# A change to a kernel

A Trainium2 kernel in Tile. Each change is traced through the code before it is run; then its result is given, and at the end why.

## The inputs

From the reference program:

~~~python
D_MODEL = 1024
BATCH = 1
SEQ = 1024
DEPTH = 1
N_META = 16
BLOCK = 128
WINDOW = 128
HEAD_DIM = 64
A_HEADS = D_MODEL // 256
A_V_DIM = 2 * HEAD_DIM
A_WIDTH = A_HEADS * A_V_DIM
B_HEADS = D_MODEL // 128
B_KV_HEADS = max(1, B_HEADS // 4)
B_GROUP = B_HEADS // B_KV_HEADS
B_WIDTH = B_HEADS * HEAD_DIM
D_FF = -(-8 * D_MODEL // (3 * 256)) * 256
EPS = 1e-6
QA_W = A_HEADS * 2 * HEAD_DIM
KA_W = A_HEADS * 2 * HEAD_DIM
VA_W = A_WIDTH
QB_W = B_WIDTH
KB_W = B_KV_HEADS * HEAD_DIM
VB_W = B_KV_HEADS * HEAD_DIM
GATE_W = D_MODEL
PROJ_W = QA_W + KA_W + VA_W + QB_W + KB_W + VB_W + 2 * GATE_W
kernel_name = "hybrid_diffattn_swa_gated_encoder"
_drawn_inputs = setup_inputs
def setup_inputs(seed: int = 0) -> dict:
    key = jax.random.key(seed)
    ks = jax.random.split(key, 20)
    def w(k, shape, fan_in):
        return jax.random.normal(k, shape, jnp.float32) * (fan_in ** -0.5)
    def gain(k, shape):
        return 1.0 + 0.02 * jax.random.normal(k, shape, jnp.float32)
    return {
        "x": jax.random.normal(ks[0], (BATCH, SEQ, D_MODEL), jnp.float32),
        "meta_tokens": jax.random.normal(ks[1], (N_META, D_MODEL), jnp.float32),
        "norm_mix": gain(ks[2], (DEPTH, D_MODEL)),
        "w_in": w(ks[3], (DEPTH, D_MODEL, PROJ_W), D_MODEL),
        "lambda_q1": 0.1 * jax.random.normal(ks[4], (DEPTH, HEAD_DIM), jnp.float32),
        "lambda_k1": 0.1 * jax.random.normal(ks[5], (DEPTH, HEAD_DIM), jnp.float32),
        "lambda_q2": 0.1 * jax.random.normal(ks[6], (DEPTH, HEAD_DIM), jnp.float32),
        "lambda_k2": 0.1 * jax.random.normal(ks[7], (DEPTH, HEAD_DIM), jnp.float32),
        "subln_gain": gain(ks[8], (DEPTH, A_V_DIM)),
        "sink_logits": 0.5 * jax.random.normal(ks[9], (DEPTH, B_HEADS), jnp.float32),
        "w_branch_a": w(ks[10], (DEPTH, A_WIDTH, D_MODEL), A_WIDTH),
        "w_branch_b": w(ks[11], (DEPTH, B_WIDTH, D_MODEL), B_WIDTH),
        "w_out": w(ks[12], (DEPTH, D_MODEL, D_MODEL), D_MODEL),
        "norm_ffn": gain(ks[13], (DEPTH, D_MODEL)),
        "w_ff_gate": w(ks[14], (DEPTH, D_MODEL, D_FF), D_MODEL),
        "w_ff_up": w(ks[15], (DEPTH, D_MODEL, D_FF), D_MODEL),
        "w_ff_down": w(ks[16], (DEPTH, D_FF, D_MODEL), D_FF),
        "norm_final": gain(ks[17], (D_MODEL,)),
    }
def setup_inputs(seed=0):
    import zlib
    import numpy as np
    out = dict(_drawn_inputs(seed))
    spreads = {}
    factors = {'norm_mix': 3.231,
     'lambda_k1': 3.904,
     'lambda_q2': 4.143,
     'subln_gain': 6.242,
     'sink_logits': 64.0,
     'norm_ffn': 3.974,
     'norm_final': 8.264}
    for name, (base, spread) in spreads.items():
        noise = np.random.default_rng([zlib.crc32(name.encode()), seed]).standard_normal(out[name].shape)
        drawn = base * np.exp(spread * noise) if base else spread * noise
        out[name] = __import__('jax').numpy.asarray(drawn.astype(out[name].dtype))
    for name, factor in factors.items():
        out[name] = (out[name] * factor).astype(out[name].dtype)
    return out
~~~

## The kernel

This version passes the check below. Parts that the changes do not touch are left out, as marked.

~~~python
from contextlib import ExitStack
from itertools import chain
import concourse.bass as bass
import concourse.tile as tile
from concourse import mybir
from concourse.masks import make_identity
from concourse._compat import with_exitstack
F32 = mybir.dt.float32
F32R = mybir.dt.float32r
BF16 = mybir.dt.bfloat16
I32 = mybir.dt.int32
AF = mybir.ActivationFunctionType
ALU = mybir.AluOpType
AX = mybir.AxisListType
PSUM = bass.MemoryType.PSUM
DRAM = bass.MemoryType.DRAM
P = 128
S = 1024
D = 1024
NM = 16
L = S + NM
DC = D // P
NT = S // P
HD = 64
AH = 4
BH = 8
BG = 2
FF = 2816
NF = FF // P
EPS = 1e-6
LAMBDA_INIT = 0.2
FAR = 1e32
SC = 5
N_WAIT = 3
PP2 = 2
COMBINE_POOL = (0, 1, 2, 3)
SLOTS = "sgsgsngsgsgstntnt"
SLOTS_LAST = "sgsgsngsgsstntnt"
S_BUFS = (2, 2)
AT_BUFS = 2
G_BUFS = 3
HOLD = 36
GT_BUFS = 4
WB_BUFS = 7
G_HEAD = 10
G_FIRST = 30
QK_BUFS = 3
W_BUFS = 2
X_BUFS = 2
T_LAG = 1
V_AT = 2
E_STEPS = 1
OP_BUFS = 8
RING_RAW = 5
PAD = 96
P_BUFS = 10
S_TMP = 2
C_BUFS = 16
STAGGER = 3
LAST_V = 6
NJ = NF // 2
SCHED = dict(schedule_with_timeline_sim=True)
C_QA, C_KA, C_VA, C_QB, C_KB, C_VB, C_GA, C_GB = 0, 512, 1024, 1536, 2048, 2176, 2304, 3328
@with_exitstack
def encoder_block(ctx: ExitStack, tc: tile.TileContext, x, meta, norm_mix, w_in, lq1, lk1, lq2, lk2,
# ... lines 66 to 71 left out
    def f32(ap):
        return ap.bitcast(F32)
    def pool(name, side="left", space=None, bufs=1):
        kw = {} if space is None else {"space": space}
        if space is not DRAM:
            kw["reuse_waits"] = "tile"
        cm = tc.tile_pool(name=name, bufs=bufs, side=side, **kw)
        p = cm.__enter__()
        return p, lambda: cm.__exit__(None, None, None)
# ... lines 81 to 83 left out
    def bank(p, tag, name, bufs):
        return p.tile([P, 512], F32, tag=tag, name=name, bufs=bufs)
    qa_d = [dram.tile([2, P, S], F32, name=f"qa_d{h}") for h in range(AH)]
    ka_d = [dram.tile([2, P, L], F32, name=f"ka_d{h}") for h in range(AH)]
    va_d = [dram.tile([P, 2, 9, P], F32, name=f"va_d{h}") for h in range(AH)]
    g_d = [dram.tile([P, S], F32, name=f"g_d{i}") for i in range(16)]
    ya_d = [dram.tile([P, S], F32, name=f"ya_d{h}") for h in range(4)]
    yb_d = [dram.tile([P, S], F32, name=f"yb_d{h}") for h in range(4)]
    ident = const.tile([P, P], F32, name="ident")
    make_identity(nc, ident)
    ones = const.tile([P, 1], F32, name="ones")
    nc.gpsimd.memset(ones, 1.0)
    neg_half = const.tile([P, 4], F32, name="neg_half")
    nc.gpsimd.memset(neg_half, -0.5)
    def split(hi, lo, src, lo_eng):
        nc.scalar.activation(hi, src, AF.Copy)
        lo_eng.tensor_tensor(lo, src, f32(hi), ALU.subtract)
    def rstd_of(ss, n, parts, name):
        r = small.tile([P, 1], F32, tag="rstd", name=name)
        nc.gpsimd.tensor_scalar(r[:parts], ss, 1.0 / n, EPS, ALU.mult, ALU.add)
        nc.gpsimd.tensor_tensor(r[:parts], r[:parts], neg_half[:parts, 0:1], ALU.pow)
        return r
    def row(p, src, n, name):
        t = p.tile([P, n], F32, name=name, bufs=1)
        nc.sync.dma_start(t, src.broadcast_to([P, n]))
        return t
    def normed(p, src, parts, gain, name, tag="xn", bufs=2, on_pool=False):
        xn = p.tile([P, D], F32, tag=tag, name=f"xn_{name}", bufs=bufs)
        ss = small.tile([P, 1], F32, tag="ss", name=f"ss_{name}")
        nc.scalar.activation(xn[:parts], src, AF.Square, accum_out=ss[:parts])
        r = rstd_of(ss[:parts], D, parts, f"rstd_{name}")
        if on_pool:
            nc.gpsimd.tensor_scalar(xn[:parts], src, r[:parts], 1.0, ALU.mult, ALU.mult)
            nc.gpsimd.tensor_tensor(xn[:parts], xn[:parts], gain[:parts], ALU.mult)
        else:
            nc.vector.scalar_tensor_tensor(xn[:parts], src, r[:parts], gain[:parts], ALU.mult, ALU.mult)
        return xn
    def transposed(pp, xn, parts, hi, lo, at, name):
        for b in range(2):
            pt = pp(f"ptn_{name}_{b}").rearrange("p (c t) -> p c t", c=4)
            for c in range(4):
                k = 4 * b + c
                nc.tensor.transpose(pt[:, c, :parts], xn[:parts, k * P:(k + 1) * P], ident[:parts, :parts])
            h = hi[:, 4 * b:4 * b + 4, at:at + parts]
            nc.scalar.activation(h, pt[:, :, :parts], AF.Copy)
            nc.vector.tensor_tensor(lo[:, 4 * b:4 * b + 4, at:at + parts], pt[:, :, :parts], f32(h), ALU.subtract)
    acon, close_acon = pool("acon", "right")
    hpool, close_hpool = pool("hpool", "right")
# ... lines 132 to 135 left out
    def pp_bank(name):
        return bank(psum1, "pp", name, 3 if psum1 is not psum2 else PP2)
    hT_hi = hpool.tile([P, DC, L], F32R, name="hT_hi")
    hT_lo = hpool.tile([P, DC, L], F32R, name="hT_lo")
    Q_CHUNKS = [(0, 512), (512, 512)]
    A_CHUNKS = [(0, 352), (352, 352), (704, 336)]
    KB_CHUNKS = [(0, 256), (256, 256), (512, 256), (768, 272)]
    QB_CHUNKS = [(0, 256), (256, 256), (512, 256), (768, 256)]
    K_CHUNKS = [(0, 384), (384, 384), (768, 272)]
    queue = []
    def prep(col, name, p=None, lo_eng=None):
        w = wpool.tile([P, DC, P], F32, tag="w", name=f"w_{name}", bufs=2)
        nc.sync.dma_start(w, w_in[:, col:col + P].rearrange("(c p) n -> p c n", p=P))
        p, bufs = (p, 1) if p else (wpool, W_BUFS)
        wh = p.tile([P, DC, P], F32R, tag="wh", name=f"wh_{name}", bufs=bufs)
        wl = p.tile([P, DC, P], F32R, tag="wl", name=f"wl_{name}", bufs=bufs)
        split(wh, wl, w, lo_eng or nc.gpsimd)
        return wh, wl
    order = [C_KB, C_QB, C_VB]
    for h in range(AH):
        order += [C_QA + h * P, C_VA + h * P, C_KA + h * P]
# ... lines 157 to 160 left out
    def ensure(n):
        while order and len(prepped) < n:
            col = order.pop(0)
            prepped[col] = prep(col, f"c{col}", lo_eng=nc.vector if col == C_QB else None)
    turning_v = []
    def project_steps(col, chunks, name, evac):
        wh, wl = prepped.pop(col)
        terms = [(wh, hT_hi), (wh, hT_lo), (wl, hT_hi)]
        for at, n in chunks:
            ps = pp_bank(f"pp_{name}_{at}")
            for c in range(DC):
                for i, (a, b) in enumerate(terms):
                    nc.tensor.matmul(ps[:, :n], a[:, c, :], b[:, c, at:at + n],
                                     start=(c == 0 and i == 0), stop=(c == DC - 1 and i == 2))
                if c == DC - 1:
                    evac(ps[:, :n], at, n)
                yield
    def project(col, chunks, name, evac):
        ensure(1)
        for i, _ in enumerate(project_steps(col, chunks, name, evac)):
            if i % DC == V_AT and turning_v:
                next(turning_v[0], None)
        ensure(W_BUFS - 1)
    def evac_split(scale, consume):
        def run(ps, at, n):
            st = stage.tile([P, 2, 512], F32R, tag="qk", name="qk_stage", bufs=QK_BUFS)
            hi, lo = st[:, 0, :n], st[:, 1, :n]
            if scale is None:
                nc.scalar.activation(hi, ps, AF.Copy)
                nc.vector.tensor_tensor(lo, ps, f32(hi), ALU.subtract)
            else:
                nc.scalar.activation(hi, ps, AF.Copy, scale=scale)
                nc.vector.scalar_tensor_tensor(lo, ps, scale, f32(hi), ALU.mult, ALU.subtract)
            consume(f32(st), at, n)
        return run
    def project_v(col, name, evac):
        vt = bpool.tile([P, L + NM], F32, tag="vt", name=f"vt_{name}", bufs=1)
        project(col, K_CHUNKS, name, lambda ps, at, n: nc.scalar.copy(vt[:, at:at + n], ps))
        nc.vector.tensor_copy(vt[:, L:L + NM], vt[:, S:L])
        def turn():
            for b in range(3):
                nb = 4 if b < 2 else 1
                kp = P if b < 2 else 2 * NM
                pt = pp_bank(f"pv_{name}_{b}").rearrange("p (c t) -> p c t", c=4)
                for i in range(nb):
                    k = 4 * b + i
                    nc.tensor.transpose(pt[:kp, i, :], vt[:, k * P:k * P + kp], ident)
                evac(pt[:kp, :nb, :], 4 * b, nb, kp)
                yield
        turning_v[:] = [turn()]
    def flush_v():
        for g in turning_v:
            for _ in g:
                pass
    bpool, close_bpool = pool("bpool")
    kb = [bpool.tile([P, 2, NT, 144], F32R, name=f"kb{g}") for g in range(BG)]
    vb = [bpool.tile([P, 9, P], F32R, name=f"vb{g}") for g in range(BG)]
    mds = [bpool.tile([P, 4, P], F32, name=f"bmd{i}") for i in range(2)]
    for i in range(2):
        nc.gpsimd.memset(f32(vb[i])[:, 8, :], 0.0)
        nc.gpsimd.memset(mds[i], 0.0)
    def kb_consume(st, at, n):
        b0, nb = at // P, n // P
        for g in range(BG):
            rows = slice(64 * g, 64 * g + 64)
            for hl in range(2):
                for var, dst in ((0, slice(64 * hl, 64 * hl + 64)), (1, slice(64 - 64 * hl, 128 - 64 * hl))):
                    nc.sync.dma_start(f32(kb[g])[dst, var, b0:b0 + nb, 0:P],
                                      st[rows, hl, :nb * P].rearrange("p (b k) -> p b k", k=P))
                    if n % P:
                        nc.sync.dma_start(f32(kb[g])[dst, var, :, P:144],
                                          st[rows, hl, nb * P:n].unsqueeze(1).broadcast_to([64, NT, NM]))
    def vb_evac(pt, k0, nb, kp):
        for g in range(BG):
            src = pt[:, :, 64 * g:64 * g + 64]
            hi = vb[g][:kp, k0:k0 + nb, 0:64]
            lo = vb[g][:kp, k0:k0 + nb, 64:128]
            nc.scalar.activation(hi, src, AF.Copy)
            nc.vector.tensor_tensor(lo, src, f32(hi), ALU.subtract)
    def new_qb(g):
        return bpool.tile([P, 4, S], F32R, tag="qb", name=f"qb{g}", bufs=1)
    def qb_steps(g, qb, jj):
        j = 2 * g + jj
        def consume(st, at, n):
            for par in range(2):
                for hl in range(2):
                    nc.sync.dma_start(f32(qb)[64 * hl:64 * hl + 64, 2 * jj + par, at:at + n],
                                      st[64 * par:64 * par + 64, hl, :n])
        return project_steps(C_QB + j * P, QB_CHUNKS if j < 2 else Q_CHUNKS, f"qb{j}", evac_split(qbs[:, j:j + 1], consume))
    def project_qb(g, qb):
        for jj in range(2):
            ensure(1)
            for _ in qb_steps(g, qb, jj):
                pass
            ensure(W_BUFS - 1)
    def attend_b(g, t, qb):
        nm = f"{g}_{t}"
        b0, b1 = max(t - 1, 0), min(t + 2, NT)
        nb = b1 - b0
        W = nb * 144
        j0 = b0 - t + 1
        tb = tbx[:, j0:j0 + nb, :].rearrange("p j k -> p (j k)")
        st = bpool.tile([P, 4, 432], F32, tag="bs", name=f"bs_{nm}", bufs=2)
        mn = small.tile([P, 4], F32, tag="bmn", name=f"bmn_{nm}")
        dn = small.tile([P, 4], F32, tag="bdn", name=f"bdn_{nm}")
        es = small.tile([P, 4], F32, tag="bes", name=f"bes_{nm}")
        hs = slice(4 * g, 4 * g + 4)
        for r in range(4):
            ps = bank(psum1, "bs", f"bps_{nm}_{r}", 2)
            for v in range(2):
                nc.tensor.matmul(ps[:, :W], qb[:, r, t * P:(t + 1) * P],
                                 kb[g][:, v, b0:b1, :].rearrange("p b k -> p (b k)"), start=(v == 0), stop=(v == 1))
            nc.vector.tensor_tensor_reduce(st[:, r, :W], ps[:, :W], tb, 2.0 ** -(4 * g + r + 1), nsink[:, 4 * g + r:4 * g + r + 1],
                                           ALU.add, ALU.min, mn[:, r:r + 1])
        nc.vector.tensor_tensor(es, mn, sinkb[:, hs], ALU.add)
        for r in range(4):
            nc.scalar.activation(st[:, r, :W], st[:, r, :W], AF.Exp, bias=mn[:, r:r + 1], scale=-1.0,
                                 accum_out=dn[:, r:r + 1])
        nc.scalar.activation(es, es, AF.Exp)
        nc.vector.tensor_tensor(dn, dn, es, ALU.add)
        nc.vector.reciprocal(dn, dn)
        for r in range(4):
            nc.gpsimd.tensor_scalar(st[:, r, :W], st[:, r, :W], dn[:, r:r + 1], 1.0, ALU.mult, ALU.mult)
        md = mds[t % 2]
        own = (t - b0) * 144 + P
        nc.gpsimd.tensor_copy(md[:, :, 0:2 * NM].rearrange("p r (a k) -> p r a k", a=2),
                              st[:, :, own:own + NM].unsqueeze(2).broadcast_to([P, 4, 2, NM]))
        def finish():
            py = bank(psum1, "by", f"bpy_{nm}", 1)
            blocks = [(k, P, (k - b0) * 144) for k in range(b0, b1)] + [(8, P, (t - b0) * 144 + P)]
            for k, kp, o in blocks:
                pt = bank(psum1, "bt", f"bpt_{nm}_{k}", 2).rearrange("p (r t) -> p r t", r=4)
                for r in range(4):
                    nc.tensor.transpose(pt[:kp, r, :], st[:, r, o:o + P] if k < 8 else md[:, r], ident)
                tr = bpool.tile([P, 2, 4, P], F32R, tag="btr", name=f"btr_{nm}_{k}", bufs=4)
                nc.scalar.activation(tr[:kp, 0], pt[:kp], AF.Copy)
                lo = tr[:, 1] if k < 8 else tr[:NM, 0]
                nc.vector.tensor_tensor(lo, pt[:lo.shape[0]], f32(tr[:lo.shape[0], 0]), ALU.subtract)
                for hl in range(2 if k < 8 else 1):
                    nc.tensor.matmul(py, vb[g][:kp, k, :], tr[:kp, hl].rearrange("p r t -> p (r t)"),
                                     start=(k == b0 and hl == 0), stop=(k == 8))
            y1 = bpool.tile([64, 512], F32, tag="by1", name=f"by1_{nm}", bufs=2)
            nc.scalar.copy(y1, py[64:128])
            nc.vector.tensor_tensor(y1, py[0:64], y1, ALU.add)
            for jj in range(2):
                for par in range(2):
                    r = 2 * jj + par
                    nc.sync.dma_start(yb_d[2 * g + jj][64 * par:64 * par + 64, t * P:(t + 1) * P],
                                      y1[:, r * P:(r + 1) * P])
        return finish
    qb = new_qb(0)
    qbs = acon.tile([P, 4], F32, name="qbs")
    for j in range(4):
        nc.gpsimd.memset(qbs[0:64, j:j + 1], -(2.0 ** (2 * j - 2)))
        nc.gpsimd.memset(qbs[64:128, j:j + 1], -(2.0 ** (2 * j - 1)))
    gmix = bpool.tile([P, D], F32, tag="bys", name="gmix", bufs=1)
    xts, xns, done, early = {}, {}, [], []
    def load_x(t):
        xts[t] = bpool.tile([P, D], F32, tag="btr", name=f"x_{t}", bufs=4)
        if t < NT:
            nc.sync.dma_start(xts[t], x[t * P:(t + 1) * P, :])
        else:
            nc.sync.dma_start(xts[t][:NM], meta)
    def norm_x(t):
        parts = P if t < NT else NM
        i = len(done)
        done.append(t)
        tag, bufs = ("vt", 1) if i % 3 == 2 else ("bs", 2)
        xns[t] = normed(bpool, xts.pop(t)[:parts], parts, gmix, f"a{t}", tag=tag, bufs=bufs)
    def turn_x(t):
        parts = P if t < NT else NM
        transposed(lambda name: bank(psum1, ("bt", "bs")[t % 2], name, 2), xns.pop(t), parts, hT_hi, hT_lo, t * P, f"a{t}")
    def advance(n):
        while n > 0 and early:
            g, left = early[0]
            next(g)
            n -= 1
            if left == 1:
                early.pop(0)
            else:
                early[0] = (g, left - 1)
    zeros = bpool.tile([P, 512], BF16, tag="by1", name="zeros", bufs=2)
    nc.vector.memset(zeros, 0.0)
    idle = bank(psum1, "by", "idle", 1)
    for _ in range(15):
        nc.tensor.matmul(idle, zeros[:, 0:P], zeros, start=True, stop=True)
    load_x(0)
    nc.sync.dma_start(gmix, norm_mix.broadcast_to([P, D]))
    load_x(1)
    ensure(2)
    w_q1 = bpool.tile([P, D], F32, tag="btr", name="w_q1", bufs=4).rearrange("p (c n) -> p c n", n=P)
# ... lines 352 to 357 left out
    zeros = bpool.tile([P, 512], BF16, tag="by1", name="zeros", bufs=2)
    nc.vector.tensor_scalar(zeros, xn0[:, 0:512], 0.0, None, ALU.mult)
    for _ in range(7):
        nc.tensor.matmul(idle, zeros[:, 0:P], zeros, start=True, stop=True)
    q1_h, q1_l = (bpool.tile([P, DC, P], F32R, tag=tag, name=f"{tag}_q1", bufs=1) for tag in ("wh", "wl"))
    split(q1_h, q1_l, w_q1, nc.vector)
# ... lines 364 to 399 left out
    dist = acon.tile([P, 1920], F32, name="dist")
    tbx = acon.tile([P, 3, 144], F32, name="tbx")
    for i in range(2):
        cols = slice(960 * i, 960 * i + 960)
        it = bpool.tile([P, 960], I32, tag="btr", name=f"it{i}", bufs=4)
        nc.gpsimd.iota(it, [[-1, 960]], base=896 - 960 * i, channel_multiplier=1)
        nc.vector.tensor_copy(dist[:, cols], it)
        neg = bpool.tile([P, 960], F32, tag="btr", name=f"neg{i}", bufs=4)
        nc.vector.tensor_scalar(neg, dist[:, cols], -1.0, None, ALU.mult)
        nc.vector.tensor_tensor(dist[:, cols], dist[:, cols], neg, ALU.max)
    far = bpool.tile([P, 384], F32, tag="btr", name="far", bufs=4)
    win = dist[:, 768:1152]
# ... lines 412 to 414 left out
    for j in range(3):
        nc.gpsimd.memset(tbx[:, j, P:144], 0.0 if j == 1 else FAR)
    no_dist = acon.tile([P, NM], F32, name="no_dist")
    nc.gpsimd.memset(no_dist, 0.0)
    far_a = acon.tile([P, 1], F32, name="far_a")
    nc.gpsimd.memset(far_a, 3e38)
    gsub = acon.tile([P, 1], F32, name="gsub")
    nc.sync.dma_start(gsub, subln.rearrange("o p -> p o"), allow_slow_non_contiguous=True)
    nc.vector.tensor_scalar(gsub, gsub, 1.0 - LAMBDA_INIT, None, ALU.mult)
    sinkb = acon.tile([P, BH], F32, name="sinkb")
    nc.sync.dma_start(sinkb, sink.broadcast_to([P, BH]))
    nsink = acon.tile([P, BH], F32, name="nsink")
    nc.vector.tensor_scalar(nsink, sinkb, -1.0, None, ALU.mult)
    neglam = acon.tile([P, 1], F32, name="neglam")
    lam_in = bpool.tile([P, 4, HD], F32, tag="by1", name="lam_in", bufs=2)
    for i, v in enumerate((lq1, lk1, lq2, lk2)):
        nc.sync.dma_start(lam_in[:, i, :], v.broadcast_to([P, HD]))
    lam_p = bpool.tile([P, 2, HD], F32, tag="bys", name="lam_p", bufs=1)
    nc.vector.tensor_tensor(lam_p, lam_in[:, 0::2, :], lam_in[:, 1::2, :], ALU.mult)
    lam_s = acon.tile([P, 2], F32, name="lam_s")
    nc.vector.tensor_reduce(lam_s, lam_p, AX.X, ALU.add)
    nc.scalar.activation(lam_s, lam_s, AF.Exp)
    nc.vector.tensor_scalar(neglam, lam_s[:, 1:2], lam_s[:, 0:1], LAMBDA_INIT, ALU.subtract, ALU.subtract)
    first_b = [attend_b(0, t, qb) for t in range(2)]
    project_v(C_VB, "vb", vb_evac)
    flush_v()
    def project_a(h):
        def q_consume(st, at, n):
            for m in range(2):
                nc.sync.dma_start(qa_d[h][m, :, at:at + n].rearrange("(a d) t -> d a t", a=2),
                                  st[64 * m:64 * m + 64, :, :n])
        def k_consume(st, at, n):
            for m in range(2):
                nc.sync.dma_start(ka_d[h][m, :, at:at + n].rearrange("(a d) t -> d a t", a=2),
                                  st[64 * m:64 * m + 64, :, :n])
        def va_evac(pt, k0, nb, kp):
            vs = stage.tile([P, 2, 4, P], F32R, tag="qk", name="va_stage", bufs=QK_BUFS)
            hi, lo = vs[:kp, 0, :nb, :], vs[:kp, 1, :nb, :]
            nc.scalar.activation(hi, pt, AF.Copy)
            nc.vector.tensor_tensor(lo, pt, f32(hi), ALU.subtract)
            nc.sync.dma_start(va_d[h][:kp, :, k0:k0 + nb, :], f32(vs)[:kp, :, :nb, :])
        project(C_QA + h * P, Q_CHUNKS, f"qa{h}", evac_split(-(2.0 ** (2 * h - 1)), q_consume))
        project_v(C_VA + h * P, f"va{h}", va_evac)
        project(C_KA + h * P, K_CHUNKS, f"ka{h}", evac_split(None, k_consume))
    def units_b(g, qb, pending=()):
        pending = list(pending)
        for t in range(len(pending), NT):
            if len(pending) > 1:
                pending.pop(0)()
            pending.append(attend_b(g, t, qb))
            if len(pending) > 1:
                pending.pop(0)()
        for p in pending:
            p()
# ... lines 469 to 479 left out
    def branch_w(p, o, src, nme, raw=None, low=None):
        w = (raw_tile(f"wbr{nme}_{o}")[:, 0:512] if raw is None else raw).rearrange("p (c n) -> p c n", n=P)
        nc.sync.dma_start(w, src[:, o * P:(o + 1) * P].rearrange("(c p) n -> p c n", p=P))
        wh = p.tile([P, 2, 4, P], F32R, tag="wh", name=f"wbh{nme}_{o}", bufs=WB_BUFS)
        split(wh[:, 0], wh[:, 1], w, low or nc.gpsimd)
        return wh
    def branch_mm(ps, w, src, tk):
        for j in range(4):
            for n, (a, b) in enumerate(((0, 0), (0, 1), (1, 0))):
                nc.tensor.matmul(ps, w[:, a, j, :], src(j, b, tk),
                                 start=(j == 0 and n == 0), stop=(j == 3 and n == 2))
    def gate_steps():
        for i in range(16):
            def g_evac(ps, at, n, i=i):
                st = gstage.tile([P, 512], F32, tag="g", name="gate_stage", bufs=G_BUFS)
                nc.scalar.copy(st, ps)
                nc.sync.dma_start(g_d[i][:, at:at + n], st)
            ensure(1)
            col = (C_GB if i < 8 else C_GA) + (i % 8) * P
            for _ in project_steps(col, Q_CHUNKS, f"g{i}", g_evac):
                yield
            ensure(W_BUFS - 1)
# ... lines 502 to 506 left out
    s0s = [apool.tile([P, 9 * P], F32, name=f"as0_{i}") for i in range(2)]
    for i in range(2):
        nc.gpsimd.memset(s0s[i][:, L + 2 * NM:], 0.0)
    def load_a(h):
        p = apool
        qs, ks = [None, None], [None, None]
        for m in (1, 0):
            q = qs[m] = p.tile([P, S], F32R, tag=f"q{m}", name=f"aq{h}_{m}")
            k = ks[m] = p.tile([P, 2, L], F32R, tag=f"k{m}", name=f"ak{h}_{m}")
            nc.sync.dma_start(f32(q), qa_d[h][m])
            nc.sync.dma_start(f32(k)[:, 0, :], ka_d[h][m])
            for hl in range(2):
                nc.sync.dma_start(f32(k)[64 - 64 * hl:128 - 64 * hl, 1, :], ka_d[h][m, 64 * hl:64 * hl + 64, :])
        v = p.tile([P, 2, 9, P], F32R, tag="v", name=f"av{h}")
        nc.gpsimd.memset(f32(v)[:, 0, 8, :], 0.0)
        nc.sync.dma_start(f32(v)[:, :, 0:8, :], va_d[h][:, :, 0:8, :])
        nc.sync.dma_start(f32(v)[:2 * NM, 0, 8, :], va_d[h][:2 * NM, 0, 8, :])
        nc.sync.dma_start(f32(v)[2 * NM:3 * NM, 0, 8, :], va_d[h][:NM, 1, 8, :])
        return qs, ks, v
    def scores_a(h, t, ld, s):
        slope = 2.0 ** -(2 * (h + 1))
        qs, ks, _ = ld
        nm = f"{h}_{t}"
        mn = small.tile([P, 2, 4], F32, tag="amn", name=f"amn_{nm}")
        dn = small.tile([P, 2], F32, tag="adn", name=f"adn_{nm}")
        u0 = 896 - t * P
        for m in (1, 0):
            s[m] = s0s[t % 2] if m == 0 else apool.tile([P, L], F32, tag="s1", name=f"as1_{nm}", bufs=S_BUFS[1])
            low = far_a
            for i, (k0, n) in enumerate(A_CHUNKS):
                ps = bank(psum2, "sc", f"aps_{nm}_{m}_{k0}", SC)
                for vv in range(2):
                    nc.tensor.matmul(ps[:, :n], qs[m][:, t * P:(t + 1) * P], ks[m][:, vv, k0:k0 + n],
                                     start=(vv == 0), stop=(vv == 1))
                parts = [(k0, min(k0 + n, S), dist[:, u0 + k0:u0 + min(k0 + n, S)])]
                if k0 + n > S:
                    parts.insert(0, (S, L, no_dist))
                for j, (a, b, far_by) in enumerate(parts):
                    nc.vector.tensor_tensor_reduce(s[m][:, a:b], ps[:, a - k0:b - k0], far_by, slope, low,
                                                   ALU.add, ALU.min, mn[:, m, i + j:i + j + 1])
                    low = mn[:, m, i + j:i + j + 1]
# ... lines 548 to 551 left out
            if m:
                (nc.gpsimd if t % 4 in COMBINE_POOL else nc.vector).tensor_scalar(
                    s[1][:, 0:L], s[1][:, 0:L], dn[:, 1:2], neglam, ALU.mult, ALU.mult)
            yield
        nc.vector.scalar_tensor_tensor(s[0][:, 0:L], s[0][:, 0:L], dn[:, 0:1], s[1][:, 0:L], ALU.mult, ALU.add)
        nc.gpsimd.tensor_copy(s[0][:, L:L + 2 * NM].rearrange("p (a k) -> p a k", a=2),
                              s[0][:, S:L].unsqueeze(1).broadcast_to([P, 2, NM]))
    def transpose_a(h, t, s, at_):
        i = t % 2
        for b in range(3):
            nb = 4 if b < 2 else 1
            kp = P
            pt = bank(psum2, "sc", f"apt_{h}_{t}_{b}", SC).rearrange("p (k t) -> p k t", k=4)
            for j in range(nb):
                k = 4 * b + j
                nc.tensor.transpose(pt[:kp, j, :], s[:, k * P:k * P + kp], ident)
            hi = at_[:kp, 4 * b:4 * b + nb, 0, i * P:(i + 1) * P]
            lo = at_[:, 4 * b:4 * b + nb, 1, i * P:(i + 1) * P] if b < 2 else hi[:NM]
            nc.scalar.activation(hi, pt[:kp, :nb], AF.Copy)
            nc.vector.tensor_tensor(lo, pt[:lo.shape[0], :nb], f32(hi)[:lo.shape[0]], ALU.subtract)
            yield
    def values_a(h, t, v, at_, py):
        cols = slice(t % 4 // 2 * 256, t % 4 // 2 * 256 + 256)
        for part in range(3):
            for k in range(3 * part, 3 * part + 3):
                kp = P
                for j, (a, b) in enumerate(((0, 0), (0, 1), (1, 0)) if k < 8 else ((0, 0),)):
                    nc.tensor.matmul(py[:, cols], v[:kp, a, k, :], at_[:kp, k, b, :],
                                     start=(k == 0 and j == 0), stop=(k == 8))
            yield
    def normed_a(h, c, py):
        nm = f"{h}_{c}"
        ysq = apool.tile([P, 512], F32, tag="ysq", name=f"ysq_{nm}", bufs=1)
        nc.scalar.activation(ysq, py, AF.Square)
        yg = apool.tile([P, 512], F32, tag="yg", name=f"yg_{nm}", bufs=2)
        nc.scalar.activation(yg, py, AF.Copy, scale=gsub)
        yield
        pst = bank(psum2, "sc", f"apst_{nm}", SC)
        for i in range(4):
            nc.tensor.matmul(pst[:, i:i + 1], ysq[:, i * P:(i + 1) * P], ones, start=True, stop=True)
        f = small.tile([P, 4], F32, tag="af", name=f"af_{nm}", bufs=2)
        nc.vector.tensor_scalar(f, pst[:, 0:4], 1.0 / P, EPS, ALU.mult, ALU.add)
        nc.gpsimd.tensor_tensor(f, f, neg_half, ALU.pow)
        for _ in range(N_WAIT):
            yield
        pf = bank(psum2, "sc", f"apf_{nm}", SC)
        for i in range(4):
            nc.tensor.transpose(pf[:, i * P:(i + 1) * P], f[:, i:i + 1].broadcast_to([P, P]), ident)
        nc.vector.tensor_tensor(yg, yg, pf, ALU.mult)
        nc.sync.dma_start(ya_d[h][:, c * 512:c * 512 + 512], yg)
# ... lines 602 to 604 left out
    def fill(n):
        while n > 0 and n_gates[0] > 0:
            n, n_gates[0] = n - 1, n_gates[0] - 1
            next(gates, None)
    acc = [None]
    def turn(done):
        h, t, s, at_, v = done
        yield from transpose_a(h, t, s[0], at_)
    def later(done):
        h, t, s, at_, v = done
        if t % 4 == 1:
            acc[0] = bank(psum2, "acc", f"apy_{h}_{t}", 1)
        yield from values_a(h, t, v, at_, acc[0])
        if t % 4 == 3:
            yield from normed_a(h, t // 4, acc[0])
    order_pe = tc.manual_schedule(engines={mybir.EngineType.PE})
    order_pe.__enter__()
    tiles, turning, tail = [], iter(()), []
    def step_tail():
        while tail and next(tail[0], True):
            tail.pop(0)
    for n in range(AH * NT + T_LAG):
        scoring, turning = iter(()), iter(())
        if n < AH * NT:
# ... lines 629 to 634 left out
            if t % 2 == 0:
                at_ = apool.tile([P, 9, 2, 256], F32R, tag="at", name=f"at{h}_{t}", bufs=AT_BUFS)
# ... lines 637 to 650 left out
        for _ in scoring:
            pass
        for _ in turning:
# ... lines 654 to 664 left out
    def half_op(p, name):
        return p.tile([P, 2, 4, 512], F32R, name=name)
    def block_pair(i, name, dtype):
        return bops.tile([P, 2, 4, 512], dtype, tag=f"x{i}", name=name, bufs=1)
# ... lines 669 to 675 left out
    def ps_bank(name):
        return bank(psum3, "bank", name, 4)
    n_gated = [0]
    def ps_bank_t(name):
        return bank(psum3, "bank_t", name, 4)
    pad, close_pad = pool("pad", "right")
    pad.tile([P, PAD // 4], F32, name="pad")
    ring, close_ring = pool("ring", "right")
    def op_tile(name):
        return ring.tile([P, 2, 512], F32R, tag="op", name=name, bufs=OP_BUFS)
    def raw_tile(name):
        return ring.tile([P, 1024], F32, tag="raw", name=name, bufs=RING_RAW)
    keep, close_keep = pool("keep", "right")
    a21, a22 = (keep.tile([P, 4, 512], F32, name=f"m_{n}") for n in ("21", "22"))
    m0, m1, ya0 = block_pair(0, "m0", F32), block_pair(1, "m1", F32), block_pair(2, "ya0", F32R)
    a11, asum, a12, w11 = m0[:, 0], m0[:, 1], m1[:, 0], m1[:, 1]
    def merged(o, half):
        return ((a11, a21), (a12, a22))[o // 4][half][:, o % 4]
    wopool, close_wo = pool("wopool", "right")
    w12, w21 = (wopool.tile([P, 4, 512], F32, name=f"w{n}") for n in ("12", "21"))
# ... lines 696 to 698 left out
    for j in range(4):
# ... lines 700 to 702 left out
        yb_t.append(ybpool.tile([P, 2, S], F32R, name=f"yb{j}"))
        if j % 2:
            for h in range(2):
                cols = slice(h * 512, h * 512 + 512)
                for k in (j - 1, j):
                    split(yb_t[k][:, 0, cols], yb_t[k][:, 1, cols], (a12, w11)[h][:, k], nc.vector)
    def yb(j, b, tk):
        return yb_t[j][:, b, tk]
    ya_t, raw_ya = {}, {}
    def load_ya(half):
        for i in range(2):
            raw_ya[half, i] = raw_tile(f"raw_ya{half}_{i}")
            for k in range(2):
                nc.sync.dma_start(raw_ya[half, i][:, k * 512:k * 512 + 512], ya_d[2 * i + k][:, half * 512:half * 512 + 512])
    def split_ya(half, j):
        hi, lo = (ya0[:, b, j] for b in range(2)) if half == 0 else (ya_t[j][:, b] for b in range(2))
        split(hi, lo, raw_ya[half, j // 2][:, j % 2 * 512:j % 2 * 512 + 512], nc.vector)
    def ya(j, b, tk):
        return ya_t[j][:, b] if tk.start else ya0[:, b, j]
# ... lines 722 to 724 left out
    def right_o(p, j):
        if p == 6:
            src = t2[j // 2][:, j % 2 * 512:j % 2 * 512 + 512]
        else:
            src = {1: w11, 2: w21, 5: w11, 3: obpools.get("w22"), 7: w12, 4: w21}[p][:, j]
        i = (1, 2, 6, 5, 3, 7, 4).index(p) % 2
        ob = rights[p, j] = obpools[i].tile([P, 2, 512], F32R, tag="ob_o", name=f"ob_o{p}_{j}", bufs=4)
        split(ob[:, 0], ob[:, 1], src, nc.vector)
    def left_o(p, j):
        oa = lefts[p, j] = op_tile(f"oa_o{p}_{j}")
        split(oa[:, 0], oa[:, 1], {1: a11, 2: a12, 6: asum, 5: a11, 3: a12}[p][:, j], nc.vector)
    def left_t(p, u):
        oa = lefts[p, u] = op_tile(f"oa_o{p}_{u}").rearrange("p a (c n) -> p a c n", n=P)
        split(oa[:, 0], oa[:, 1], {7: a21, 4: a22}[p][:, :, u * P:(u + 1) * P], nc.vector)
    obpools[0] = wopool
    def load_wo(w, row, col):
        nc.sync.dma_start(w, w_o[row * 512:row * 512 + 512, col * 512:col * 512 + 512].rearrange("(c p) n -> p c n", p=P))
    def gated(i, o, half, w, src):
        tk = slice(half * 512, half * 512 + 512)
        gt = ypool.tile([P, 512], F32, tag="gt", name=f"gt_{i}_{o}_{half}", bufs=GT_BUFS)
        nc.sync.dma_start(gt, g_d[8 * i + o][:, tk])
        nc.scalar.activation(gt, gt, AF.Sigmoid)
        n_gated[0] += 1
        ps = (ps_bank_t if n_gated[0] % 2 else ps_bank)(f"ppa_{o}_{half}_{i}")
        branch_mm(ps, w, src, tk)
        return gt, ps, tk
# ... lines 751 to 770 left out
    for j in range(4):
        ya_t[j] = yapool.tile([P, 2, 512], F32R, name=f"ya1_{j}")
# ... lines 773 to 775 left out
    for n, (o, half) in enumerate(order_a):
# ... lines 777 to 779 left out
        nc.vector.tensor_tensor(gt, gt, ps, ALU.mult)
        nc.gpsimd.tensor_tensor(merged(o, half), gt, merged(o, half), ALU.add)
        if 4 <= n < 8:
            right_o(2, n - 4)
# ... lines 784 to 799 left out
    def h2_tile(name):
        return h2pool.tile([P, D], F32, tag="h2", name=name, bufs=NT)
# ... lines 802 to 806 left out
    first_f = [late_pool.tile([P, 1024], F32, name=f"first_f{i}") for i in range(2)]
    h2_d = [dram.tile([P, D], F32, name=f"h2_d{t}") for t in range(NT)]
    def out_add(t, q, ps):
        cols = slice(q * 512, q * 512 + 512)
        nc.vector.tensor_tensor(h2[t][:, cols], h2[t][:, cols], ps, ALU.add)
    first, rest, order_pm = (1, 2), (6, 5, 7, 3, 4), (1, 2, 6, 5, 7, 3, 4)
    N_EARLY, N_KEPT = 4, 1
# ... lines 814 to 819 left out
    a_d = {p: [dram.tile([P, 512], F32, name=f"aop_{p}_{j}") for j in range(NJ)] for p in order_pm}
    ops, prepared, used, loaded, freed = {}, [0], [0], [0], [0]
    def prepare(limit=OP_BUFS):
        while prepared[0] < len(steps):
            kind, s = steps[prepared[0]]
            need = 1 if kind == "f" else 2
            if used[0] + need > limit or (kind == "d" and prepared[0] >= nf + loaded[0]):
                break
            used[0] += need
            ops[kind, s] = weights(s[2], s[0], s[1]) if kind == "f" else ops_pm(*s)
            prepared[0] += 1
        while prepared[0] >= nf and loaded[0] < min(len(steps) - nf, freed[0] + RING_RAW):
            load_d(*steps[nf + loaded[0]][1])
            loaded[0] += 1
    raws, temps, spools = {}, {}, []
    def load_unit(i, fp, ahead=None):
        src = (w_g, w_u)[i]
        if ahead is not None:
            w = ahead.rearrange("p (c n) -> p c n", n=P)
            nc.sync.dma_start(w, src[:, fp * 256:fp * 256 + P].rearrange("(c p) n -> p c n", p=P))
            raws[i, fp, 0], raws[i, fp, 1] = w[:, 0:4], w[:, 4:8]
            return
        for kh in range(2):
            w = raw_tile(f"wf{i}_{fp}_{kh}").rearrange("p (c n) -> p c n", n=256)
            nc.sync.dma_start(w, src[kh * 512:kh * 512 + 512, fp * 256:fp * 256 + 256].rearrange("(c p) n -> p c n", p=P))
            raws[i, fp, kh] = w
    def weights(i, fp, p):
        if (p == 1 and fp) or (p == 6 and fp < N_EARLY):
            load_unit(i, fp, raw_tile(f"wf{i}_{fp}") if p == 1 and fp < N_EARLY else None)
        nm = f"{i}_{fp}_{p}"
# ... lines 850 to 852 left out
        src = {1: a11, 2: a12, 6: a11, 7: a21, 3: a12, 4: a22}.get(p)
        if p == 6:
            s1 = temps[i, fp] = spools[0].tile([P, 4, P], F32, tag="s", name=f"s1_{nm}", bufs=S_TMP)
# ... lines 856 to 862 left out
        op = op_tile(f"wop_{nm}").rearrange("p a (c n) -> p a c n", n=P)
        split(op[:, 0], op[:, 1], src, nc.vector if (p in first and 0 < fp < N_EARLY) or (p == 6 and not fp) else nc.gpsimd)
        return op
    wt, late, raws_d = {}, [], {}
    def load_d(p, j):
        ra = raws_d[p, j] = raw_tile(f"ra_{p}_{j}")
        def block(row, col, out):
            r = (2 * j + row) * P
            nc.sync.dma_start(out, w_d[r:r + P, col * 512:col * 512 + 512])
        nc.sync.dma_start(ra[:, 0:512], a_d[p][j])
        if p == 1:
# ... lines 874 to 882 left out
    def ops_pm(p, j):
        nm = f"{p}_{j}"
# ... lines 885 to 887 left out
        def later(*steps):
            late.extend(steps)
# ... lines 890 to 903 left out
        oa, ob = op_tile(f"oa_{nm}"), op_tile(f"ob_{nm}")
        split(oa[:, 0], oa[:, 1], left, nc.gpsimd if p in (7, 3) or p == 4 and j < NJ - LAST_V else nc.vector)
        split(ob[:, 0], ob[:, 1], right, nc.vector)
        if p > 1:
# ... lines 908 to 911 left out
    def four(t):
        return t.rearrange("p (c t) -> p c t", c=4)
    xns, sums_t, held = {}, {}, {}
    def norm_f(t):
        xn = raw_tile(f"xn_f{t}")
        ss = small.tile([P, 1], F32, tag="ss", name=f"ss_f{t}")
        nc.scalar.activation(xn, h2[t], AF.Square, accum_out=ss)
        r = rstd_of(ss, D, P, f"rstd_f{t}")
        nc.vector.scalar_tensor_tensor(xn, h2[t], r, gffn, ALU.mult, ALU.mult)
        nc.sync.dma_start(h2_d[t], h2[t])
        xns[t] = xn
    def turn_f(t):
        xn = xns.pop(t)
        half, u = divmod(t, 4)
        cols = slice(u * P, u * P + P)
        pts = []
        kept = None if half else h2_tile(f"kept_{u}")
        for b in range(2):
            pt = four(ps_bank_t(f"ptn_f{t}_{b}"))
            for c in range(4):
                k = 4 * b + c
                nc.tensor.transpose(pt[:, c, :], xn[:, k * P:(k + 1) * P], ident)
            pts.append(pt)
            if b or not half:
                op = b22 if half else (b11, b21)[b]
                nc.scalar.activation(op[:, 0, :, cols], pt, AF.Copy)
                nc.vector.tensor_tensor(op[:, 1, :, cols], pt, f32(op[:, 0, :, cols]), ALU.subtract)
            if not half:
                nc.scalar.copy(four(kept[:, b * 512:b * 512 + 512]), pt)
        if not half:
            held[u] = kept
            return
        kept, more = held.pop(u), h2_tile(f"ts_{u}")
# ... lines 945 to 964 left out
    def product_o(p, j, u):
        oa, ob = lefts[p, j], rights[p, j]
        for k, (a, b) in enumerate(((0, 0), (0, 1), (1, 0))):
            nc.tensor.matmul(sets_o[p][u], oa[:, a, u * P:(u + 1) * P], ob[:, b, :],
                             start=(p in (1, 5) and j == 0 and k == 0),
                             stop=(p in (2, 3) and j == 3 and k == 2), skip_group_check=True)
    def product_t(p, u):
        oa = lefts[p, u]
        for j in range(4):
            for a, b in ((0, 0), (0, 1), (1, 0)):
                nc.tensor.matmul(set1[u], oa[:, a, j, :], rights[p, j][:, b, :], start=False,
                                 stop=(p == 4 and j == 3 and a == 1), skip_group_check=True)
    def ahead(n):
        if n + 8 < 20:
            p, j = steps_o[n + 8]
            right_o(p, j)
            left_o(p, j)
        else:
            right_o((7, 4)[n // 4 - 3], n % 4)
            left_t(*order_t[n - 12])
# ... lines 985 to 1007 left out
    TURN_O = {2: 0, 3: 1, 4: 2, 5: 3, 6: 4}
# ... lines 1009 to 1028 left out
    def p_tile(name):
        return pcopy.tile([P, 512], F32, tag="pc", name=name, bufs=P_BUFS)
    def c_tile(name):
        return cpools[0].tile([P, 512], F32, tag="c", name=name, bufs=C_BUFS) if cpools else p_tile(name)
    def split_t(u, ps_):
        cols = slice(u * P, u * P + P)
        for p in ps_:
            split(t_ops[p][:, 0, :, cols], t_ops[p][:, 1, :, cols], sums_t[u][p], nc.vector)
    st = {}
# ... lines 1038 to 1040 left out
        nm = f"{i}_{fp}"
# ... lines 1042 to 1053 left out
        def result(key, src, other=None):
            if i == 0:
                c = g[key] = (p_tile if key == "11" and fp < N_EARLY else c_tile)(f"c_{nm}_{key}")
                if other is not None:
                    nc.vector.tensor_tensor(c, src, other, ALU.add)
                    src = c
                nc.scalar.activation(c, src, AF.Silu)
            else:
                if other is not None:
                    nc.vector.tensor_tensor(other, src, other, ALU.add)
                    src = other
                nc.vector.tensor_tensor(g[key], g[key], src, ALU.mult)
# ... lines 1066 to 1095 left out
    TURN = {0: 5, 2: 6, 4: 7}
    SPLIT = {2: (0, (6, 5)), 3: (1, (6, 5)), 5: (2, (6, 5)), 7: (3, (6, 5))} | {8 + u: (u, (7, 4)) for u in range(4)}
# ... lines 1098 to 1115 left out
    y = ypool.tile([P, NT, D], F32, name="y")
    wtpool, close_wt = pool("wtpool")
    wt.update({n: wtpool.tile([P, NJ, 512], F32, name=f"wd_{n}") for n in "abcde"})
    upool, close_u = pool("upool")
    nfin = upool.tile([P, D], F32, name="nfin")
# ... lines 1121 to 1124 left out
    sums, sets = {}, {}
    BANKS = {1: 1, 6: 1, 7: 1, 4: 1, 2: 2, 5: 5, 3: 5}
    TARGET = {1: (0, 0), 2: (0, 0), 6: (0, 1), 3: (0, 1), 5: (1, 1), 7: (1, 1), 4: (1, 0)}
    LOADS = {2: (0, 0, 0), 6: (4, 0, 1), 5: (4, 1, 1), 3: (4, 1, 0)}
    def product_d(p, j, us_):
        oa, ob = ops["d", (p, j)]
        if BANKS[p] not in sets:
            sets[BANKS[p]] = [(ps_bank_t if BANKS[p] > 1 else ps_bank)(f"pd_{p}_{u}") for u in range(4)]
        ps = sets[BANKS[p]]
        for u in us_:
            for k, (a, b) in enumerate(((0, 0), (0, 1), (1, 0))):
                nc.tensor.matmul(ps[u], oa[:, a, u * P:(u + 1) * P], ob[:, b, :],
                                 start=(p in (1, 2, 5) and j == 0 and k == 0),
                                 stop=(p in (2, 3, 4) and j == NJ - 1 and k == 2), skip_group_check=True)
    def evict(p, u):
        half, col = TARGET[p]
        t, cols = 4 * half + u, slice(col * 512, col * 512 + 512)
# ... lines 1142 to 1144 left out
        if p in (2, 3, 7, 4):
            if t not in sums:
                sums[t] = upool.tile([P, 2], F32, name=f"ss_o{t}")
            sq = upool.tile([P, 512], F32, tag="sq", name=f"sq_{t}_{col}", bufs=2)
# ... lines 1149 to 1160 left out
        o = upool.tile([P, D], F32, tag="o", name=f"o_{t}", bufs=2)
        r = small.tile([P, 1], F32, tag="rstd", name=f"rstd_o{t}")
# ... lines 1163 to 1171 left out
    def finish_last(t, src):
        ss = sums[t]
        r = small.tile([P, 1], F32, tag="rstd", name=f"rstd_o{t}")
        nc.gpsimd.tensor_scalar(r, ss[:, 0:1], ss[:, 1:2], 1.0 / D, ALU.add, ALU.mult)
        nc.gpsimd.tensor_tensor(r, r, neg_half[:, 0:1], ALU.pow)
        yield
        o = upool.tile([P, D], F32, tag="o", name=f"o_{t}", bufs=2)
        nc.vector.scalar_tensor_tensor(o[:, 0:512], src, r, nfin[:, 0:512], ALU.mult, ALU.mult)
        nc.sync.dma_start(out[t * P:(t + 1) * P, 0:512], o[:, 0:512])
        nc.scalar.activation(o[:, 512:], y[:, t, 512:], AF.Copy, scale=r)
        nc.scalar.dma_start(out[t * P:(t + 1) * P, 512:], o[:, 512:])
    def advance_all():
        for g in list(running):
            if next(g, True):
                running.remove(g)
# ... lines 1187 to 1230 left out
_INS = ['x', 'meta_tokens', 'norm_mix', 'w_in', 'lambda_q1', 'lambda_k1', 'lambda_q2', 'lambda_k2',
        'subln_gain', 'sink_logits', 'w_branch_a', 'w_branch_b', 'w_out', 'norm_ffn', 'w_ff_gate',
        'w_ff_up', 'w_ff_down', 'norm_final']
_OUTS = [((1, 1024, 1024), 'float32')]
def kernel(**inputs):
# ... lines 1236 to 1242 left out
    for name in _INS:
        a = _np.ascontiguousarray(inputs[name])
        arrays[f"in_{name}_dram"] = a
        args.append(nc.dram_tensor(f"in_{name}_dram", a.shape, _mybir.dt.from_np(a.dtype), kind="ExternalInput").ap())
    for i, (shape, dtype) in enumerate(_OUTS):
        dt = _mybir.dt.from_np(_np.dtype(dtype))
        args.append(nc.dram_tensor(f"out_{i}_dram", shape, dt, kind="ExternalOutput").ap())
# ... lines 1250 to 1255 left out
~~~

## The check

Each version is built for the chip and then run in the instruction-level simulator with its race detector on. The run must end, and the outputs must be finite and agree with the reference within bounds. A version can fail by a data race, a semaphore race, a deadlock, NaN or inf, wrong values, a read of memory that it has not written, or a refusal by the build. The simulator fills memory that was never written with NaN and refuses most reads of bytes that still belong to an earlier tile. Tile gives a tile its slot at its first write; tiles of one tag take their slots in the order in which the code first writes them, while other ready work may be reordered; a deadlock over slots is found when the kernel is built. The race detector takes semaphore waits and drains, with what follows from them, as order. Queue order serves between TensorE's matmuls and transposes, except in the row-tile case below; on another engine it does not order a compute instruction's write after an earlier compute instruction's read, whatever the distance. It also counts as data races, when nothing orders them, two engines on one PSUM bank and 32-partition quadrant, reads included; two matmuls from different row tiles of one tiling mode into one bank and quadrant; and two Pool instructions in which different Q7 cores both read or both write the same 16 partitions, the cores being counted from each operand's start partition. A wait on an engine's compute instruction covers its earlier compute instructions. Most reads of SBUF or PSUM bytes last written under another tensor's name are refused, padding included.

## Change 1, to the kernel above

~~~diff
--- before.py
+++ after.py
@@ -193,14 +193,16 @@
                 nc.vector.scalar_tensor_tensor(lo, ps, scale, f32(hi), ALU.mult, ALU.subtract)
             consume(f32(st), at, n)
         return run
-    def project_v(col, name, evac):
-        vt = bpool.tile([P, L + NM], F32, tag="vt", name=f"vt_{name}", bufs=1)
+    def project_v(col, name, evac, copies=2):
+        vt = bpool.tile([P, S + P], F32, tag="vt", name=f"vt_{name}", bufs=1)
+        n_meta = copies * NM
         project(col, K_CHUNKS, name, lambda ps, at, n: nc.scalar.copy(vt[:, at:at + n], ps))
-        nc.vector.tensor_copy(vt[:, L:L + NM], vt[:, S:L])
+        nc.vector.tensor_copy(vt[:, L:S + n_meta].rearrange("p (a k) -> p a k", k=NM),
+                              vt[:, S:L].unsqueeze(1).broadcast_to([P, copies - 1, NM]))
         def turn():
             for b in range(3):
                 nb = 4 if b < 2 else 1
-                kp = P if b < 2 else 2 * NM
+                kp = P if b < 2 else n_meta
                 pt = pp_bank(f"pv_{name}_{b}").rearrange("p (c t) -> p c t", c=4)
                 for i in range(nb):
                     k = 4 * b + i
@@ -214,11 +216,11 @@
                 pass
     bpool, close_bpool = pool("bpool")
     kb = [bpool.tile([P, 2, NT, 144], F32R, name=f"kb{g}") for g in range(BG)]
-    vb = [bpool.tile([P, 9, P], F32R, name=f"vb{g}") for g in range(BG)]
-    mds = [bpool.tile([P, 4, P], F32, name=f"bmd{i}") for i in range(2)]
-    for i in range(2):
-        nc.gpsimd.memset(f32(vb[i])[:, 8, :], 0.0)
-        nc.gpsimd.memset(mds[i], 0.0)
+    vb = [bpool.tile([P, 8, P], F32R, name=f"vb{g}") for g in range(BG)]
+    vbm = [bpool.tile([P, 4, P], F32R, name=f"vbm{g}") for g in range(BG)]
+    for g in range(BG):
+        nc.gpsimd.memset(f32(vbm[g]), 0.0)
+    mds = [bpool.tile([P, P], F32, name=f"bmd{i}") for i in range(2)]
     def kb_consume(st, at, n):
         b0, nb = at // P, n // P
         for g in range(BG):
@@ -232,11 +234,13 @@
                                           st[rows, hl, nb * P:n].unsqueeze(1).broadcast_to([64, NT, NM]))
     def vb_evac(pt, k0, nb, kp):
         for g in range(BG):
-            src = pt[:, :, 64 * g:64 * g + 64]
-            hi = vb[g][:kp, k0:k0 + nb, 0:64]
-            lo = vb[g][:kp, k0:k0 + nb, 64:128]
-            nc.scalar.activation(hi, src, AF.Copy)
-            nc.vector.tensor_tensor(lo, src, f32(hi), ALU.subtract)
+            cols = slice(64 * g, 64 * g + 64)
+            parts = [(pt[:, :, cols], vb[g][:, k0:k0 + nb])] if k0 < 8 else [
+                (pt[32 * r:32 * r + 32, 0, cols], vbm[g][32 * r:32 * r + 32, r]) for r in range(4)]
+            for src, dst in parts:
+                hi, lo = (dst[..., 64 * i:64 * i + 64] for i in range(2))
+                nc.scalar.activation(hi, src, AF.Copy)
+                nc.vector.tensor_tensor(lo, src, f32(hi), ALU.subtract)
     def new_qb(g):
         return bpool.tile([P, 4, S], F32R, tag="qb", name=f"qb{g}", bufs=1)
     def qb_steps(g, qb, jj):
@@ -283,22 +287,32 @@
             nc.gpsimd.tensor_scalar(st[:, r, :W], st[:, r, :W], dn[:, r:r + 1], 1.0, ALU.mult, ALU.mult)
         md = mds[t % 2]
         own = (t - b0) * 144 + P
-        nc.gpsimd.tensor_copy(md[:, :, 0:2 * NM].rearrange("p r (a k) -> p r a k", a=2),
+        nc.gpsimd.tensor_copy(md.rearrange("p (r a k) -> p r a k", r=4, a=2),
                               st[:, :, own:own + NM].unsqueeze(2).broadcast_to([P, 4, 2, NM]))
         def finish():
             py = bank(psum1, "by", f"bpy_{nm}", 1)
             blocks = [(k, P, (k - b0) * 144) for k in range(b0, b1)] + [(8, P, (t - b0) * 144 + P)]
             for k, kp, o in blocks:
                 pt = bank(psum1, "bt", f"bpt_{nm}_{k}", 2).rearrange("p (r t) -> p r t", r=4)
+                tr = bpool.tile([P, 2, 4, P], F32R, tag="btr", name=f"btr_{nm}_{k}", bufs=4)
+                if k == 8:
+                    nc.tensor.transpose(pt[:, 0, :], md, ident)
+                    tm = tr[:, 0, 0, :]
+                    nc.scalar.activation(tm, pt[:, 0, :], AF.Copy)
+                    for r in range(4):
+                        at = slice(32 * r, 32 * r + NM)
+                        nc.vector.tensor_tensor(tm[at], pt[at, 0, :], f32(tm[at]), ALU.subtract)
+                    for r in range(4):
+                        nc.tensor.matmul(py[:, r * P:(r + 1) * P], vbm[g][:, r, :], tm, start=False, stop=(r == 3),
+                                         skip_group_check=True)
+                    continue
                 for r in range(4):
-                    nc.tensor.transpose(pt[:kp, r, :], st[:, r, o:o + P] if k < 8 else md[:, r], ident)
-                tr = bpool.tile([P, 2, 4, P], F32R, tag="btr", name=f"btr_{nm}_{k}", bufs=4)
-                nc.scalar.activation(tr[:kp, 0], pt[:kp], AF.Copy)
-                lo = tr[:, 1] if k < 8 else tr[:NM, 0]
-                nc.vector.tensor_tensor(lo, pt[:lo.shape[0]], f32(tr[:lo.shape[0], 0]), ALU.subtract)
-                for hl in range(2 if k < 8 else 1):
-                    nc.tensor.matmul(py, vb[g][:kp, k, :], tr[:kp, hl].rearrange("p r t -> p (r t)"),
-                                     start=(k == b0 and hl == 0), stop=(k == 8))
+                    nc.tensor.transpose(pt[:kp, r, :], st[:, r, o:o + P], ident)
+                nc.scalar.activation(tr[:, 0], pt, AF.Copy)
+                nc.vector.tensor_tensor(tr[:, 1], pt, f32(tr[:, 0]), ALU.subtract)
+                for hl in range(2):
+                    nc.tensor.matmul(py, vb[g][:, k, :], tr[:, hl].rearrange("p r t -> p (r t)"),
+                                     start=(k == b0 and hl == 0), stop=False, skip_group_check=True)
             y1 = bpool.tile([64, 512], F32, tag="by1", name=f"by1_{nm}", bufs=2)
             nc.scalar.copy(y1, py[64:128])
             nc.vector.tensor_tensor(y1, py[0:64], y1, ALU.add)
@@ -436,7 +450,7 @@
     nc.scalar.activation(lam_s, lam_s, AF.Exp)
     nc.vector.tensor_scalar(neglam, lam_s[:, 1:2], lam_s[:, 0:1], LAMBDA_INIT, ALU.subtract, ALU.subtract)
     first_b = [attend_b(0, t, qb) for t in range(2)]
-    project_v(C_VB, "vb", vb_evac)
+    project_v(C_VB, "vb", vb_evac, 8)
     flush_v()
     def project_a(h):
         def q_consume(st, at, n):
~~~

### Trace

1. The hunks, in order.
- `project_v`: `vt` (tag "vt", bufs=1) grows from `L + NM` = 1056 to `S + P` = 1152 columns. The meta copy becomes a broadcast of `copies - 1` repeats, and `kp` for b = 2 becomes `n_meta`.
- `vb` shrinks to 8 blocks. `vbm[g]` [128, 4, 128] is new and zeroed. `mds` shrinks to [128, 128] and loses its memset.
- `vb_evac`: block 8 goes to `vbm` in four 32-partition pieces.
- `attend_b`: `md` is filled as (r, a, k). In `finish`, k = 8 uses one transpose into a "bt" bank, `tm` in a "btr" tile, four subtracts and four matmuls into column slices of `py` (tag "by").
- The B call passes `copies` = 8.

2. Is every column of `vt` that `turn` reads written? `K_CHUNKS` writes 0:384, 384:768 and 768:1040.
- copies = 8: `n_meta` = 128. The copy writes `vt[:, 1040:1152]`, 112 columns = 7 × 16, from 1024:1040 repeated 7 times. Source and destination are disjoint. At b = 2, k = 8, the transpose reads 1024:1152, all written, and the tile ends at 1152.
- copies = 2 (the A heads): the copy writes 1040:1056, one repeat, and the transpose reads 1024:1056. Columns 1056:1152 are unwritten and unread.

Both cases are covered.

3. What does `vbm` hold? After the b = 2 transpose, partition p of `pt[:, 0]` holds the V row of meta token p mod 16. `evac(pt[:128, :1, :], 8, 1, 128)` takes the second branch.
- r = 0: partitions 0:32 go to `vbm[g][0:32, 0]`, hi in columns 0:64 and lo in 64:128.
- r = 2: partitions 64:96 go to `vbm[g][64:96, 2]`.
- r = 3: partitions 96:128 go to `vbm[g][96:128, 3]`.

Starts are 0, 32, 64 and 96, each 32 long, equal for source and destination. The other partitions of slice r keep the zero from `nc.gpsimd.memset(f32(vbm[g]), 0.0)`, written under the same tensor before any read. The subtract has one PSUM input and one SBUF input. ScalarE and VectorE both read one bank and quadrant, but the subtract reads `f32(hi)`, which gives a wait on its activation. The next group's activation on the same quadrant is an ordinary pool-tile access from another engine on the same bank, which Tile serialises within a tile. For k0 = 0 and 4, `vb[g][:, k0:k0 + 4]` covers blocks 0 to 7 with `kp` = 128, so all of `vb` is written.

4. The memset of `mds` is gone; is anything left unwritten? `md.rearrange("p (r a k) -> p r a k", r=4, a=2)` gives k = 128 / 8 = 16 = `NM`, so the copy writes all 128 columns on all partitions. Column 32r + 16a + k holds head r's probability for meta key k. Source and destination start at partition 0, so each Q7 core handles its own 16 partitions. No later instruction depended on the removed memsets except through the bytes, and those are now overwritten in full.

5. Is `md` overwritten before its `finish` is traced? `first_b` fills mds[0] and mds[1] for t = 0 and 1. In `units_b` at t = 2, `pending` has two entries, so finish 0 is traced, then `attend_b(2)` writes mds[0], then finish 1. At t = 3, one entry is pending, attend 3 writes mds[1], and finish 2 follows. At t = 7, attend 7 writes mds[1] after finish 5 was traced at t = 6. Each read precedes the next write of that buffer in program order, and Tile tracks the write after read. The calls of `units_b` lie in lines left out.

6. The arithmetic of k = 8. `transpose(pt[:, 0, :], md, ident)` puts head r, copy a, key k on partition 32r + 16a + k, with queries as columns. The activation writes hi into `tm` on all 128 partitions. The subtract on `slice(32 * r, 32 * r + NM)` covers 0:16, 32:48, 64:80 and 96:112, and replaces hi by `pt - hi` = lo in place, with input and output identical. Partitions 16:32, 48:64, 80:96 and 112:128 keep hi. The matmul for head r contracts over 128 partitions with `vbm[g][:, r, :]`, nonzero only on 32r:32r+32, where both halves hold the same V. It yields V·(lo + hi), V hi on output partitions 0:64 and V lo on 64:128, and `y1` adds these. The other heads' rows meet zeros and are finite. Output columns `r * P:(r + 1) * P` match the `p (r t)` order of the window blocks and `y1[:, r * P:(r + 1) * P]`.

7. Are the PSUM bits right for `start=False` on slices? For t = 0, blocks are k = 0, 1, 8. For t = 4 they are 3, 4, 5, 8, and for t = 7 they are 6, 7, 8. The first matmul, `k == b0 and hl == 0`, has start and writes 128 partitions × 512 columns. By the Trainium skill, "PSUM — Partial Sum Buffer", it clears the bits of the bank and sets them on the columns it writes, and a later matmul without the first flag adds where the bit is set. All 512 columns are set, so each slice accumulates. The transposes go to "bt" banks, other live tiles, and do not clear the bits of `py`. The same page says the last flag has no effect, so `stop=(r == 3)` alone changes no value, and every matmul of this group except none carries `skip_group_check=True`, the new loop included.

8. Order on TensorE. All matmuls into `py` use K = 128 and M = 128 from partition 0, so there is no row tiling. The Trainium skill, "TensorE: Matmul & The Clock Gate", states that matmuls start and end in program order. The read `py[64:128]` depends on all four column slices.

9. Stale reads in `pt` and `tr` at k = 8. Only `pt[:, 0, :]` is written and only it is read. Only `tr[:, 0, 0, :]` is written and the moving operand is exactly `tm`, 128 columns of float32r, written by the activation and subtracts as float32r. The subtracts wait on the activation through `tm`, which also separates the two engines on the bank.

10. Slots. Moving the `tr` allocation ahead of the transposes does not move its first write, which is still the activation. Each block takes one "bt" and one "btr" tile, released within the block, so no new cycle forms.

11. Space per partition in `bpool`. `vb` drops 2 × 512 B, `vbm` adds 2 × 2048 B, `mds` drops 2 × 1536 B, a net of 0. Tag "vt" was sized at max(4224, 4096) and is now 4608, a growth of 384 B. The full total needs lines left out and cannot be formed.

12. Weighing. No fault follows from the printed lines. The riskiest new access is the sliced accumulation into `py` with `start=False`, closed by the full-bank `start=(k == b0 and hl == 0)` matmul. Next is the unzeroed `md`, closed by the copy over all 128 columns. The remaining doubt is the 384 B of growth against an unknown margin. The version is expected to pass.

Verdict before the run: it passes the check (chance of passing: 82 in 100).

### Result

The version passed the check. It also gave the right result on a Trainium2 chip.

## Why change 1 passed

A near version failed with a data race:

~~~text
PsumBankConflict: PSUM bank conflict (core 0): PE WRITE(bpy_0_0_1031) and the earlier PE WRITE(bpy_0_0_1031) both use PSUM bank 0, partitions 0-31, and nothing orders them: the earlier instruction is PE instruction #535 and engine PE is only synchronized with PE instructions through #525. PSUM collision: two Tensor Engine matmuls from different row tiles (stationary operands at SBUF partitions 0 and 32, tiling mode 32x128) write the same PSUM bank quadrant (partitions 0-127 and 0-127) without ordering. The PE array runs different row tiles of one tiling mode concurrently; on trn2 this is NRT error 1004 (PSUM_COLLISION) at 4 or more fp32 columns per matmul and silently wrong sums at 1-2 colum [cut]
~~~

From that version to this one:

~~~diff
--- before.py
+++ after.py
@@ -217,5 +217,8 @@
     bpool, close_bpool = pool("bpool")
     kb = [bpool.tile([P, 2, NT, 144], F32R, name=f"kb{g}") for g in range(BG)]
-    vb = [bpool.tile([P, 9, P], F32R, name=f"vb{g}") for g in range(BG)]
+    vb = [bpool.tile([P, 8, P], F32R, name=f"vb{g}") for g in range(BG)]
+    vbm = [bpool.tile([P, 4, P], F32R, name=f"vbm{g}") for g in range(BG)]
+    for g in range(BG):
+        nc.gpsimd.memset(f32(vbm[g]), 0.0)
     mds = [bpool.tile([P, P], F32, name=f"bmd{i}") for i in range(2)]
     def kb_consume(st, at, n):
@@ -232,9 +235,11 @@
     def vb_evac(pt, k0, nb, kp):
         for g in range(BG):
-            src = pt[:, :, 64 * g:64 * g + 64]
-            hi = vb[g][:kp, k0:k0 + nb, 0:64]
-            lo = vb[g][:kp, k0:k0 + nb, 64:128]
-            nc.scalar.activation(hi, src, AF.Copy)
-            nc.vector.tensor_tensor(lo, src, f32(hi), ALU.subtract)
+            cols = slice(64 * g, 64 * g + 64)
+            parts = [(pt[:, :, cols], vb[g][:, k0:k0 + nb])] if k0 < 8 else [
+                (pt[32 * r:32 * r + 32, 0, cols], vbm[g][32 * r:32 * r + 32, r]) for r in range(4)]
+            for src, dst in parts:
+                hi, lo = (dst[..., 64 * i:64 * i + 64] for i in range(2))
+                nc.scalar.activation(hi, src, AF.Copy)
+                nc.vector.tensor_tensor(lo, src, f32(hi), ALU.subtract)
     def new_qb(g):
         return bpool.tile([P, 4, S], F32R, tag="qb", name=f"qb{g}", bufs=1)
@@ -299,6 +304,5 @@
                         nc.vector.tensor_tensor(tm[at], pt[at, 0, :], f32(tm[at]), ALU.subtract)
                     for r in range(4):
-                        at = slice(32 * r, 32 * r + 32)
-                        nc.tensor.matmul(py[:, r * P:(r + 1) * P], vb[g][at, 8, :], tm[at], start=False, stop=(r == 3),
+                        nc.tensor.matmul(py[:, r * P:(r + 1) * P], vbm[g][:, r, :], tm, start=False, stop=(r == 3),
                                          skip_group_check=True)
                     continue
~~~

The weakest place was the group of four meta-key matmuls into `py`, all in one PSUM bank. The near version sliced them per head, `vb[g][at, 8, :], tm[at]` with `at = slice(32 * r, 32 * r + 32)`, so each had K = 32 at partition 0, 32, 64 or 96. Those are different row tiles. The message names stationary operands at partitions 0 and 32, tiling mode 32x128, both writing `bpy_0_0_1031`; these are r = 0 and r = 1. Their columns differ, but the bank and quadrants are shared.

The rule comes from the message and from the Trainium skill, "PSUM — Partial Sum Buffer": different row tiles may not access one bank at once, and queue order does not separate them. Both give error 1004 on trn2 at 4 or more fp32 columns per matmul, and these matmuls write 128; no chip run of the near version is shown.

The passing line is `nc.tensor.matmul(py[:, r * P:(r + 1) * P], vbm[g][:, r, :], tm, ...)`. It contracts over all 128 partitions from 0, so no row tiling arises and queue order serves. Head selection moves into the data: `nc.gpsimd.memset(f32(vbm[g]), 0.0)` leaves 96 partitions of slice r zero, and `vb_evac` fills only `vbm[g][32 * r:32 * r + 32, r]`. The starting kernel used `kp` = 128 from partition 0 for block 8, which protected it too.

The trace in hindsight. Step 8 decided it: K = 128 and M = 128 from partition 0, so no row tiling. Steps 3 and 6 supplied the zero padding that makes it exact. Step 12 ranked the accumulation bits as the riskiest point and left out the row-tile conflict, which is what the near version met. The result settles the doubt of steps 11 and 12: the 384 B of growth fits. Step 5 rested on left-out calls of `units_b`, and step 11 on a total needing left-out lines.

To carry over. When a change splits a matmul into pieces that write one PSUM tile, check each stationary operand's start partition and K: 32-row slices at different starts are different row tiles, and in one tiling mode, with nothing ordering them, they collide in one bank and quadrant even on disjoint columns. A zero-padded operand over all 128 partitions keeps them in queue order.
